# A change to a kernel

A Trainium2 kernel in raw Bass. Each change is traced through the code before it is run; then its result is given, and at the end why.

## The inputs

From the reference program:

~~~python
D_MODEL = 1024
BATCH = 1
SEQ = 512
DEPTH = 1
D_CONV = D_MODEL // 2
CONV_WIDTH = 31
M_INNER = D_MODEL // 2
M_HEADS = 4
M_HEAD_DIM = M_INNER // M_HEADS
QK_CONV_WIDTH = 4
CHUNK = 64
N_GROUPS = 4
E_PER_GROUP = 8
N_EXPERTS = N_GROUPS * E_PER_GROUP
TOP_K = 2
D_EXPERT = D_MODEL // 2
EXPERT_ROWS = 128
RMS_EPS = 1e-6
LN_EPS = 1e-5
IN_WIDTHS = (D_CONV, D_CONV, M_INNER, M_INNER, M_INNER, M_INNER, M_HEADS, M_HEADS, D_MODEL, D_MODEL)
D_IN = 2 * D_CONV + 4 * M_INNER + 2 * M_HEADS + 2 * D_MODEL
DEPTH_2 = 2
N_A_LAYERS = DEPTH_2 // 2
N_B_LAYERS = DEPTH_2 - N_A_LAYERS
A_HEADS = 8
A_DK = 128
A_DV = 128
A_CONV = 4
A_CHUNK = 64
A_QK = A_HEADS * A_DK
A_V = A_HEADS * A_DV
A_IN = 2 * A_QK + 2 * A_V + 2 * A_HEADS
B_HEADS = 16
B_KV_HEADS = 4
B_GROUP = B_HEADS // B_KV_HEADS
B_DH = 64
B_WINDOW = 128
B_BLOCK = 128
FFN_DIM = 2816
FFN_CONV = 3
EPS = 1e-6
_drawn_inputs = setup_inputs
def setup_inputs(seed=0):
    out = dict(first_inputs(seed))
    for name, value in second_inputs(seed + 1).items():
        if name != "x":
            out[name + "_2"] = value
    return out
def setup_inputs(seed=0):
    import zlib
    import numpy as np
    out = dict(_drawn_inputs(seed))
    spreads = {}
    factors = {'g_norm1': 6.671,
     'conv_dw_b': 5.256,
     'conv_ln_g': 8.0,
     'conv_ln_b': 6.669,
     'qk_conv_b': 7.338,
     'm_norm_g': 8.0,
     'g_norm2': 3.239,
     'b_rg': 8.0,
     'b_re': 8.0,
     'kv_norm_2': 3.631,
     'kv_b_2': 3.668,
     'b_norm_2': 6.147,
     'b_b_q_2': 8.0,
     'b_b_o_2': 9.834,
     'f_conv_b_2': 2.992,
     'b_sinks_2': 7.7}
    for name, (base, spread) in spreads.items():
        noise = np.random.default_rng([zlib.crc32(name.encode()), seed]).standard_normal(out[name].shape)
        drawn = base * np.exp(spread * noise) if base else spread * noise
        out[name] = __import__('jax').numpy.asarray(drawn.astype(out[name].dtype))
    for name, factor in factors.items():
        out[name] = (out[name] * factor).astype(out[name].dtype)
    return out
~~~

## The kernel

This version passes the check below. Parts that the changes do not touch are left out, as marked.

~~~python
from contextlib import ExitStack
import numpy as np
import concourse.bass as bass
from concourse import mybir
ALU = mybir.AluOpType
ACT = mybir.ActivationFunctionType
AX = mybir.AxisListType.X
F32 = mybir.dt.float32
F32R = mybir.dt.float32r
I32 = mybir.dt.int32
P = 128
D = 1024
T = 512
KD = D // P
NT = T // P
# ... lines 16 to 19 left out
QTAPS = 4
MH = 4
E = 32
NG = 4
# ... lines 24 to 32 stand in the diff
AH = 16
HD = 64
KVH = 4
FF = 2816
# ... lines 37 to 45 left out
    NVEC += _w
ROWS = [("b_router", NG + E), ("a_gate", 2 * DH), ("kv_b_v", 256), ("sinks", AH)]
ROFF, NROW = {}, 0
for _n, _w in ROWS:
# ... lines 50 to 56 stand in the diff
    NCST += _w
UNITS1 = [f"in{i}" for i in range(10)] + ["conv_out", "m_out", "w_out0", "w_out1"]
UNITS2 = ([f"a_in{i}" for i in range(8)] + ["a_out0", "a_out1"] + [f"up0_{i}" for i in range(FU)]
          + [f"down0_{i}" for i in range(6)] + ["kv", "w_q0", "w_q1", "w_o0", "w_o1"]
# ... lines 61 to 63 left out
UIDX = {n: i for i, n in enumerate(UNITS)}
# ... lines 65 to 100 left out
def build(nc, xt_in, wada, wall, wexp, w_if, w_router, w_ab, vecs, rows, b_if, cst_in, ints, att_bias, out_t):
# ... lines 102 to 105 left out
    with ctx:
# ... lines 107 to 109 left out
        def S(name):
            if name not in sems:
                sems[name] = ctx.enter_context(nc.semaphore(name))
            return sems[name]
        PS = ctx.enter_context(nc.psum_tensor("PS", [P, 8, 512], F32))
# ... lines 115 to 127 left out
        A = sb("A", [P, 59, 512])
# ... lines 129 to 140 left out
        def C(name):
            w = dict(CONSTS)[name]
            return cst[:, COFF[name]:COFF[name] + w]
# ... lines 144 to 146 left out
        ident, ones = C("ident"), C("ones")
# ... lines 148 to 157 left out
        blki = sb("blki", [1, 2 * PAIRS_ALL + 1], I32)
        used_r = [0]
        def carve(*dims):
            n = int(np.prod(dims))
            v = A[:, 48:59, :].rearrange("p a b -> p (a b)")[:, used_r[0]:used_r[0] + n]
            used_r[0] += n
            if len(dims) == 2:
                return v.rearrange("p (a b) -> p a b", b=dims[1])
            if len(dims) == 3:
                return v.rearrange("p (a b c) -> p a b c", b=dims[1], c=dims[2])
            return v
        lg = carve(NT, NG + E)
        rs = [carve(NT) for _ in range(14)]
        r4 = [carve(NT, NG) for _ in range(3)]
# ... lines 172 to 178 stand in the diff
        posi = sb("posi", [P, 2, NT], I32)
        rstdT = sb("rstdT", [P, NT])
        wab = sb("wab", [P, KD, 2 * DH])
# ... lines 182 to 212 left out
        o_sum, o_std = [sb(f"o_{n}", [P, NT, DH]) for n in ("sum", "std")]
        l_sum = [A[:, u, :] for u in (24, 25, 26, 27, 28, 29, 54, 55, 56, 57, 58)] + [rstd[:]] + [A[:, u, :] for u in (24, 25, 26, 27)]
        g_last = ab[:, :, 0:DH]
# ... lines 216 to 226 stand in the diff
                if first <= u and u + n <= first + size:
                    return v[:, u - first:u - first + n, :]
        PRODUCTS = 5
        def m_done(i, step):
            return PRODUCTS * i + (step + 1)
        def rwait(eng, sem, value):
            eng.wait_ge(sem, value)
            eng.sem_inc(S("waits"), 1)
        def doubles(eng):
            eng.wait_ge(S("blocks"), 1)
            return eng.value_load(blki[0:1, 2 * PAIRS_ALL:2 * PAIRS_ALL + 1], min_val=DOUBLES_MIN, max_val=DOUBLES_MAX)
# ... lines 238 to 288 left out
        def _(sp):
# ... lines 290 to 323 left out
            def gate_of(q, j, e):
                sp.dma_start(moe_gate[q][j], e[:, 0].rearrange("a p k n -> p (a k) n")).then_inc(S(f"wg{q}{j}"), 16)
            def up_of(j, e):
                sp.dma_start(moe_up[j], e[:, 1].rearrange("a p k n -> p (a k) n")).then_inc(S(f"wu{j}"), 16)
            def down_of(j, e):
                sp.dma_start(moe_dn[j], e[:, 2].rearrange("a p k n -> p (a k) n")).then_inc(S(f"wd{j}"), 16)
# ... lines 330 to 334 left out
            up_of(1, wexp[1:2])
            sp.wait_ge(S("mm"), UNIT_USED["w_out0"])
            gate_of(1, 0, wexp[2:3])
            sp.wait_ge(S("mm"), UNIT_USED["w_out1"])
            down_of(0, wexp[0:1])
            gate_of(1, 1, wexp[3:4])
            for t in range(NT):
                sp.wait_ge(S("ht_ev"), t + 1)
                sp.dma_start(f_tok[t * P:(t + 1) * P, :], A[:, 40 + 2 * t:42 + 2 * t, :].rearrange("p a b -> p (a b)")).then_inc(S("f_tok"), 16)
            sp.wait_ge(S("logits"), 2)
            down_of(1, wexp[1:2])
# ... lines 346 to 370 stand in the diff
                sp.dma_start(ring[:, u % 2], wall[u]).then_inc(S(f"unit{u % 2}"), 16)
            for j in range(2):
                rwait(sp, S(f"sc{j}"), 32 * n + 16 * NT)
            rwait(sp, S("m_pc"), 2 * PRODUCTS * n)
# ... lines 375 to 379 left out
            def load_up(layer):
# ... lines 381 to 383 left out
                with sp.Fori(0, (FU - 3) // 2) as i:
                    for j in range(2):
                        sp.wait_ge(S("mm"), 8 * i + UNIT_USED[UNITS[u0 + j]])
                        sp.dma_start(ring[:, (u0 + j) % 2], wall[bass.ds(2 * i + u0 + 2 + j, 1)].rearrange("a p k n -> p (a k) n")).then_inc(S(f"unit{(u0 + j) % 2}"), 16)
# ... lines 388 to 406 left out
        def _(pe):
# ... lines 408 to 603 left out
            pe.wait_ge(S("asg"), 1)
            every = asg[2].rearrange("p a b -> p (a b)")
            mm(PS[:, 7, 0:NT * E], ones, every, start=True, stop=True)
            mm(PS[:, 6, 0:NT * E], C("tri_strict"), every, start=True, stop=True).then_inc(S("rank"), 1)
            n = doubles(pe)
            pe.wait_ge(S("ht_ev"), NT)
            def rows_T(count):
                for j in range(2):
                    pe.wait_ge(S(f"xg{j}"), count)
                for k in range(KD):
# ... lines 614 to 620 stand in the diff
                    for j in range(2):
                        last = mm(PS[HALF * j:HALF * (j + 1), bank, :], x_main[:, k // 4, (k % 4) * P + HALF * j:(k % 4) * P + HALF * (j + 1)],
                                  w[j][:, k, :], start=k == 0, stop=k == KD - 1)
                last.then_inc(S("m_pc"), 1)
            rows_T(16)
            with pe.Fori(0, n) as d:
                for q in range(2):
                    for j in range(2):
                        pe.wait_ge(S(f"wg{q}{j}"), 16 * d + 16)
                    pe.wait_ge(S("m_x"), 4 * d + (2 * q + 1))
                    main_of(3, moe_gate[q])
                    for j in range(2):
# ... lines 633 to 654 stand in the diff
                    for j in range(2):
                        pe.wait_ge(S(f"wd{j}"), 32 * d + 16 * (q + 1))
                    for half in range(2):
                        for k in range(4):
                            for j in range(2):
                                last = mm(PS[HALF * j:HALF * (j + 1), 6 + half, :], hT_main[:, k * P + HALF * j:k * P + HALF * (j + 1)],
# ... lines 661 to 672 stand in the diff
                for k in range(KD):
                    last = nc.tensor.transpose(PS[:, k, t * P:(t + 1) * P], A[:, 16 + 2 * t + k // 4, (k % 4) * P:(k % 4 + 1) * P], ident)
                    if t == NT - 1:
# ... lines 676 to 776 left out
            def row_sums(c):
                heads(6 * (c % 2), lambda hd: dl[1][:, c, hd:hd + 1].broadcast_to([P, P]), lambda hd: C("tri_incl")).then_inc(S("d_gc"), 1)
# ... lines 779 to 973 left out
        def _(act):
            a_ = nc.scalar.activation
            chain = [0]
            def link(ins):
                chain[0] += 1
                ins.then_inc(S("act"), 1)
                act.wait_ge(S("act"), chain[0])
# ... lines 981 to 983 left out
            def norm(n, between=()):
# ... lines 985 to 998 left out
                inv_sqrt(token_scale if n == 3 else rstd[:], PS[:, NORM_BANK[n], :], 0, 1.0 / (QUARTER * D if n in GROUPED else D)).then_inc(S("std"), 1)
            act.wait_ge(S("small"), 32)
            act.wait_ge(S("eps"), 5)
            a_(sil_rows[:, :, 0:1], V("c", 0, KD).rearrange("p (a b) -> p a b", b=1), ACT.Silu).then_inc(S("eps"), 1)
            a_(silc[:], V("c", 0, KD), ACT.Silu).then_inc(S("eps"), 1)
            norm(0)
            def ada_rows_out(a):
                act.wait_ge(S("ada_row"), a + 1)
                a_(ada_sums(a), PS[:, ada_bank(a), :], ACT.Copy).then_inc(S("ada_ev"), 1)
            def w_hi_in(p):
                if p < PIECES_IN:
# ... lines 1010 to 1013 left out
                    a_(in_hi(p), ring[:, g % 2, :, j * P:(j + 1) * P], ACT.Copy).then_inc(S("w_hi"), 1)
            for a in range(4):
                ada_rows_out(a)
            for k in range(KD):
                act.wait_ge(S("h"), k + 1)
                a_(x_r[:, k, :], h[:, k, :], ACT.Copy).then_inc(S("h_hi"), 1)
# ... lines 1020 to 1029 left out
            for g in range(10):
                for j in range(4):
# ... lines 1032 to 1036 left out
                    a_(A[:, 4 * g + j, :], PS[:, 4 * (g % 2) + j, :], ACT.Copy if g in (0, 2, 3, 4) else ACT.Sigmoid).then_inc(S("ev_act"), 1)
                    if g == 0 and j == 0:
                        ada_rows_out(5)
                    if p == 36:
                        act.wait_ge(S("gT_mm"), 1)
                        a_(A[:, 16:20, :], PS[:, 0:4, :], ACT.Copy).then_inc(S("ev_act"), 1)
                    if p == 37:
                        for n, m in enumerate(HEAD_ORDER):
                            act.wait_ge(S("qk_cv"), n + 1)
                            a_(A[:, 44 + m, :], A[:, 44 + m, :], ACT.Silu).then_inc(S("qk"), 1)
# ... lines 1047 to 1054 left out
            def out_w_hi(q):
# ... lines 1056 to 1058 left out
                    act.wait_ge(S("mm"), out_tile(q - 4))
                a_(out_hi(q), ring[:, slot, ks, cols], ACT.Copy).then_inc(S("w_hi"), 1)
            def last_w_hi(p):
# ... lines 1062 to 1065 left out
                a_(in_hi(p), ring[:, slot, :, (p % 4) * P:(p % 4 + 1) * P], ACT.Copy).then_inc(S("w_hi"), 1)
            act.wait_ge(S("gT_ev"), 1)
            for hd in range(MH):
# ... lines 1069 to 1071 left out
                for s in range(NT):
# ... lines 1073 to 1075 left out
                    if s < NT - 1:
                        a_(A[:, 52 + s, (s + 1) * P:T], A[:, 0, (s + 1) * P:T], ACT.Exp, bias=bias).then_inc(S("ml_w"), 1)
                if hd == 0:
                    for i in range(CT):
                        act.wait_ge(S("cl_n"), i + 1)
                        a_(A[:, 40 + i, :], A[:, 40 + i, :], ACT.Silu, bias=V("conv_ln_b", i)).then_inc(S("ya_in"), 1)
# ... lines 1082 to 1085 left out
                for i in HEAD_INPUTS[hd]:
                    act.wait_ge(S("ya_in"), i + 1)
                    a_(h_r[:, i, :], A[:, 40 + i, :], ACT.Copy).then_inc(S("h_hi"), 1)
# ... lines 1089 to 1102 left out
            for hd in range(MH):
                out_w_hi(8 + hd)
                act.wait_ge(S("hm"), hd + 1)
                a_(hid_r[:, 16 + hd, :], A[:, 8 + hd, :], ACT.Copy).then_inc(S("h_hi"), 1)
            for q in range(12, 16):
                out_w_hi(q)
            for k in range(KD):
# ... lines 1110 to 1112 left out
                a_(merged_hi(k), A[:, 24 + k, :], ACT.Copy).then_inc(S("h_hi"), 1)
# ... lines 1114 to 1120 left out
            a_(lgT, PS[:, 1, :], ACT.Copy).then_inc(S("rexp"), 1)
            for t in range(NT):
                act.wait_ge(S("ht_mm"), t + 1)
                a_(A[:, 40 + 2 * t:42 + 2 * t, :], PS[:, 2 + 2 * (t % 2):4 + 2 * (t % 2), :], ACT.Copy).then_inc(S("ht_ev"), 1)
            act.wait_ge(S("rg"), 1)
            a_(r4[0], r4[0], ACT.Exp).then_inc(S("rexp"), 1)
            act.wait_ge(S("rg"), 2)
            a_(rs[8], rs[8], ACT.Exp).then_inc(S("rexp"), 1)
            n = doubles(act)
            def rows_out(count):
# ... lines 1131 to 1137 stand in the diff
                    done, turned = 2 * PRODUCTS * d, 8 * d
# ... lines 1139 to 1145 stand in the diff
                    act.wait_ge(S("m_pc"), done + m_done(q, 3))
                    rwait(act, S("sc0"), 32 * d + 16 * (q + NT))
# ... lines 1148 to 1155 stand in the diff
                act.wait_ge(S(f"unit{slot}"), 16 * (u // 2 + 1) if load_count is None else load_count)
                if free_count is not None or u > NU1:
                    act.wait_ge(S("mm"), tile_done(u - 1, j) if free_count is None else free_count)
                a_(w_hi_r[:, :, j * P:(j + 1) * P], ring[:, slot, :, j * P:(j + 1) * P], ACT.Copy).then_inc(S("w_hi"), 1)
            def h_hi(ready, count, src=None, dst=None):
                for k in range(KD):
                    act.wait_ge(S(ready), count - KD + k + 1)
                    a_((h_hi_r if dst is None else dst)[:, k, :], h[:, k, :] if src is None else A[:, src + k, :], ACT.Copy).then_inc(S("h_hi"), 1)
            def x_hi(n, gain_name, first=0, dst=h_hi_r, free=None):
                for k in range(KD):
# ... lines 1166 to 1168 left out
                    a_(dst[:, k, :], x[:, k, :], ACT.Identity, scale=V(gain_name, first + k)).then_inc(S("h_hi"), 1)
# ... lines 1170 to 1177 left out
            def sum_out(i):
# ... lines 1179 to 1181 left out
                a_(l_sum[i], PS[:, 4 * ((i // 4 + 1) % 2) + i % 4, :], ACT.Copy).then_inc(S("l_ev"), 1)
            for m in range(24):
# ... lines 1184 to 1204 left out
                a_(u, u, ACT.Silu).then_inc(S("a_silu"), 1)
# ... lines 1206 to 1217 left out
            for g in (6, 7):
                for j in range(4):
# ... lines 1220 to 1223 left out
                    a_(u, u, ACT.Silu).then_inc(S("ev_act"), 1)
# ... lines 1225 to 1235 left out
            for t in range(NT):
                b = 4 * (t % 2)
                act.wait_ge(S("vk_mm"), 2 * t + 1)
                a_(v_tok[t], heads_of(b), ACT.Copy).then_inc(S("vt"), 1)
                act.wait_ge(S("vk_mm"), 2 * t + 2)
                a_(k_tok[t], heads_of(b + 2), ACT.Copy).then_inc(S("kt"), 1)
# ... lines 1242 to 1257 left out
            a_(inv_t[32:64, :, 32:64], inv_t[32:64, :, 0:32], ACT.Copy).then_inc(S("d_la"), 1)
# ... lines 1259 to 1264 left out
            for c in range(NT):
                act.wait_ge(S("d_lm"), NT + c + 1)
                for lo in (0, 64):
                    a_(inv[c][lo:lo + 32, :, lo + 32:lo + 64], PS[lo:lo + 32, 4 + c, 0:256].rearrange("p (a b) -> p a b", b=32), ACT.Copy, scale=-1.0).then_inc(S("d_la"), 1)
            for c in range(NT):
                act.wait_ge(S("d_lm"), 4 * NT + c + 1)
                a_(kw[:, :, c * P:(c + 1) * P], heads_of(2 * (c % 2)), ACT.Copy, scale=-1.0).then_inc(S("d_la"), 1)
# ... lines 1272 to 1281 left out
            def o_hi(c):
                cols = slice(c * P, (c + 1) * P)
                act.wait_ge(S("o"), 2 * c + 2)
                a_(hid_r[:, 0:DH, cols], h[:, :, cols], ACT.Copy).then_inc(S("h_hi"), 2)
# ... lines 1286 to 1389 left out
        def _(dve):
            chain = [0]
            ts, tt, stt, cp = nc.vector.tensor_scalar, nc.vector.tensor_tensor, nc.vector.scalar_tensor_tensor, nc.vector.tensor_copy
            def link(ins):
                chain[0] += 1
                ins.then_inc(S("dve"), 1)
                dve.wait_ge(S("dve"), chain[0])
# ... lines 1397 to 1522 left out
            def out_w_lo(q):
                slot, ks, cols = out_piece(q)
                dve.wait_ge(S("w_hi"), PIECES_IN + q + 1)
                tt(ring_r[:, slot, ks, cols], ring[:, slot, ks, cols], out_hi(q).bitcast(F32), ALU.subtract).then_inc(S("w_lo"), 1)
            def last_w_lo(p):
                slot, cols = unit_slot(f"w_out{p // 4}"), slice((p % 4) * P, (p % 4 + 1) * P)
                dve.wait_ge(S("w_hi"), PIECES_IN + 16 + p + 1)
                tt(ring_r[:, slot, :, cols], ring[:, slot, :, cols], in_hi(p).bitcast(F32), ALU.subtract).then_inc(S("w_lo"), 1)
            def merged_lo(k):
                dve.wait_ge(S("h_hi"), 2 * KD + k + 1)
                tt(a_r(24 + k)[:, 0, :], A[:, 24 + k, :], merged_hi(k).bitcast(F32), ALU.subtract).then_inc(S("h_lo"), 1)
            def head_weights(hd):
                dve.wait_ge(S("ml_s"), s_scores(hd))
                for s in range(NT):
                    dve.wait_ge(S("ml_w"), 7 * hd + min(2 * s + 2, 7))
                    stt(A[:, 52 + s, s * P:T], score_place(s), float(P) ** -0.5, A[:, 52 + s, s * P:T], ALU.mult, ALU.mult).then_inc(S("ml_p"), 1)
# ... lines 1539 to 1547 left out
            for hd in range(MH):
# ... lines 1549 to 1552 left out
                for i in HEAD_INPUTS[hd]:
                    dve.wait_ge(S("h_hi"), KD + i + 1)
                    tt(h_hi_r[:, 2 + i, :], A[:, 40 + i, :], h_r[:, i, :].bitcast(F32), ALU.subtract).then_inc(S("h_lo"), 1)
# ... lines 1556 to 1558 left out
                dve.wait_ge(S("mm"), out_tile(q))
# ... lines 1560 to 1569 left out
            for hd in range(MH):
                dve.wait_ge(S("ml_mu"), hd + 1)
                stt(A[:, 8 + hd, :], PS[:, 4 + hd, :], -1.0 / P, A[:, 8 + hd, :], ALU.mult, ALU.add).then_inc(S("ml_d"), 1)
# ... lines 1573 to 1580 left out
            for hd in range(MH):
                dve.wait_ge(S("h_hi"), KD + CT + hd + 1)
                tt(hid_r[:, 8 + hd, :], A[:, 8 + hd, :], hid_r[:, 16 + hd, :].bitcast(F32), ALU.subtract).then_inc(S("h_lo"), 1)
# ... lines 1584 to 1630 left out
            tt(both[:], ident[:, 0:NG + E], ident[:, HALF:HALF + NG + E], ALU.add).then_inc(S("eps"), 1)
# ... lines 1632 to 1635 left out
            tt(r4[0], lg[:, :, 0:NG], b3(rs[0], NG), ALU.subtract).then_inc(S("rg"), 1)
# ... lines 1637 to 1647 left out
            first_of(r8[4], r8[3], rs[4], "iota8", EPG, r8[1])
            tt(rs[8], rs[4], rs[3], ALU.subtract).then_inc(S("rg"), 1)
            for c in range(2):
                link(tt(four(asg[c]), over_g(r8[2 + 2 * c]), over_e(r4[1]), ALU.mult))
            tt(asg[2], asg[0], asg[1], ALU.add).then_inc(S("asg"), 1)
            def by_expert(v):
                return v.rearrange("p (a b) -> p a b", a=1).broadcast_to([P, NT, E])
            dve.wait_ge(S("rank"), 1)
            in_tile, rank = (PS[:, b, 0:NT * E].rearrange("p (a b) -> p a b", b=E) for b in (7, 6))
            link(nc.vector.memset(asg[5][:, 0, :], 0.0))
            link(cp(asg[5][:, 1, :], in_tile[:, 0, :]))
            for t in range(1, NT):
# ... lines 1660 to 1676 stand in the diff
                link(nc.vector.tensor_reduce(rs[9 + c], asg[4], AX, ALU.add))
                cp(posi[:, c, :], rs[9 + c]).then_inc(S("posi"), 1)
            pend = er[4][0:1, :].rearrange("p (a b) -> p a b", a=1).broadcast_to([1, MORE, E])
            link(tt(blk[0:1], pend, C("iotab")[0:1, :].rearrange("p (a b) -> p a b", b=1).broadcast_to([1, MORE, E]), ALU.is_le))
# ... lines 1681 to 1687 stand in the diff
            link(nc.vector.tensor_reduce(rs[1], r4[0], AX, ALU.add))
            link(nc.vector.reciprocal(rs[2], rs[1]))
            link(ts(rs[5], rs[8], 1.0, None, ALU.add))
            link(nc.vector.reciprocal(rs[6], rs[5]))
            link(tt(wtok[:, 0, :], rs[6], rs[2], ALU.mult))
# ... lines 1693 to 1699 stand in the diff
                for q in range(2):
                    dve.wait_ge(S("m_sg"), 4 * d + (2 * q + 1))
# ... lines 1702 to 1710 stand in the diff
                cols = slice(j * P, (j + 1) * P)
                tt(ring_r[:, slot, :, cols], ring[:, slot, :, cols], w_hi_r[:, :, cols].bitcast(F32), ALU.subtract).then_inc(S("w_lo"), 1)
            for j in range(4):
                w_lo(NU1, j)
            dve.wait_ge(S("small2"), 112)
            link(cp(wab_hi, wab[:]))
            link(tt(wab_lo, wab[:], wab_hi.bitcast(F32), ALU.subtract))
            for t in range(NT):
# ... lines 1719 to 1722 left out
                stt(yy, y2[:, 0:D], wtok[:, 0, t:t + 1], yy, ALU.mult, ALU.add).then_inc(S("y_sum"), 1)
            def a_lo(k):
                dve.wait_ge(S("h_hi"), KD * (1 + MIX_SETS) + k + 1)
                stt(h_r[:, k, :], x[:, k, :], gm[:, 0, k:k + 1], h_hi_r[:, k, :].bitcast(F32), ALU.mult, ALU.subtract).then_inc(S("h_lo"), 1)
            for k in range(KD):
                dve.wait_ge(S("yT"), k + 1)
                stt(x[:, k, :], PS[:, k, :], mod[:, 40 + k:41 + k], x[:, k, :], ALU.mult, ALU.add).then_inc(S("xt"), 1)
# ... lines 1730 to 1735 left out
            def h_lo(src=None):
                for k in range(KD):
                    dve.wait_ge(S("h_hi"), KD * h_sets[0] + k + 1)
                    v, r, top = (h[:, k, :], h_r[:, k, :], h_hi_r[:, k, :]) if src is None else (A[:, src + k, :], top_r[:, k, :], hb_hi_r[:, k, :])
                    tt(r, v, top.bitcast(F32), ALU.subtract).then_inc(S("h_lo"), 1)
                h_sets[0] += 1
            def x_lo(split, ks, gain_name, first=0, dst=h_r, top=h_hi_r, free=None):
                for k in ks:
# ... lines 1744 to 1746 left out
                    stt(dst[:, k, :], x[:, k, :], V(gain_name, first + k), top[:, k, :].bitcast(F32), ALU.mult, ALU.subtract).then_inc(S("h_lo"), 1)
# ... lines 1748 to 1757 left out
            cp(ab_rows, PS[0:2 * DH, 4, :]).then_inc(S("ab_ev"), 1)
# ... lines 1759 to 1766 left out
            for m in range(24):
# ... lines 1768 to 1774 left out
                if m == 8:
# ... lines 1776 to 1781 left out
                    stt(dl[1][:], dl[1][:], -1.0, glast[:].rearrange("p (a b) -> p a b", a=1).broadcast_to([P, NT, DH]), ALU.mult, ALU.mult).then_inc(S("g"), 1)
# ... lines 1783 to 1789 left out
                if m in (20, 21):
                    for i in range(4 * (m - 20), 4 * (m - 20) + 4):
                        dve.wait_ge(S("l_r"), i + 1)
                        stt(A[:, i, :], A[:, i, :], float(P) ** -0.5, l_sum[i], ALU.mult, ALU.mult).then_inc(S("l_n"), 1)
# ... lines 1794 to 1811 left out
            cp(dl[2][:], PS[:, 7, 0:32].rearrange("p (a b) -> p a b", b=DH)).then_inc(S("gc"), 1)
# ... lines 1813 to 1824 left out
            for c in range(NT):
# ... lines 1826 to 1828 left out
                cp(dl[5][:, c, :], attn[c][:, :, P - 1]).then_inc(S("d_dl"), 1)
# ... lines 1830 to 1895 left out
            def ffn(layer, g_up, g_dn):
# ... lines 1897 to 1900 left out
                def unit(u, par, i):
                    done = [0]
                    def flink(ins):
                        done[0] += 1
                        ins.then_inc(S("dve_f"), 1)
                        dve.wait_ge(S("dve_f"), LINKS * u + (LINKS * FU * layer + done[0]))
                    for j in range(4):
# ... lines 1908 to 1918 left out
                        stt(t[:, 2:T], z[:, 0:T - 2], col("f_conv_w", 3 * layer * 2 * FT), t[:, 2:T], ALU.mult, ALU.add).then_inc(S("ev_dve"), 1)
# ... lines 1920 to 1925 left out
                def hidden(tiles):
                    for t in tiles:
                        dve.wait_ge(S("f_hi"), FT * layer + t + 1)
                        tt(hid_r[:, t, :], A[:, t, :], hidden_hi(t).bitcast(F32), ALU.subtract).then_inc(S("f_lo"), 1)
# ... lines 1930 to 1952 left out
            for j in range(4):
# ... lines 1954 to 1957 left out
                if j < 2:
                    link(tt(A[:, 8 + j, :], src, rstd[:], ALU.mult))
                    ts(A[:, 8 + j, :], A[:, 8 + j, :], V("kv_b", j), None, ALU.add).then_inc(S("ev_dve"), 1)
                else:
                    if j == 2:
                        dve.wait_ge(S("rT_mm"), 1)
                        cp(rstdT[:], PS[:, 3, 0:NT]).then_inc(S("rT"), 1)
                        dve.wait_ge(S("rT"), 1)
                    for t in range(2 * j - 4, 2 * j - 2):
                        part = slice(256 * (t % 2), 256 * (t % 2) + 256)
# ... lines 1968 to 1971 left out
            for m in range(2):
                for j in range(4):
# ... lines 1974 to 1977 left out
                    ts(A[:, 4 * m + j, :], A[:, 4 * m + j, :], V("b_b_q", 4 * m + j), float(HD) ** -0.5, ALU.add, ALU.mult).then_inc(S("ev_dve"), 1)
            def maxima(u):
# ... lines 1980 to 1993 left out
                ts(sm[0][:, j, :], sm[3][:, j, :], -1.0, None, ALU.mult).then_inc(S("at_m"), 1)
                tt(sm[2][:, j, :], sink, sm[3][:, j, :], ALU.subtract).then_inc(S("at_m"), 1)
# ... lines 1996 to 2001 left out
            def block_lo(b):
                cols = slice(b * P, (b + 1) * P)
                dve.wait_ge(S("h_hi"), KD * h_sets[0] + 2 * (b + 1))
                tt(h_r[:, :, cols], h[:, :, cols], h_hi_r[:, :, cols].bitcast(F32), ALU.subtract).then_inc(S("h_lo"), 2)
# ... lines 2006 to 2028 left out
        def _(pool):
# ... lines 2030 to 2032 left out
            for t in range(NT):
                for c in range(2):
                    pool.indirect_dma_start(slots, bass.IndirectOffsetOnAxis(ap=posi[:, c, t:t + 1], axis=0),
                                            tok[:, 2 * t + c, :], None).then_inc(S(f"sc{c}"), 16)
            n = doubles(pool)
# ... lines 2038 to 2044 stand in the diff
                pool.indirect_dma_start(xg[j].rearrange("p a b -> p (a b)"), None, f_tok,
                                        bass.IndirectOffsetOnAxis(ap=idx[0:rows_of[j], q, j, 0:1], axis=0), bounds_check=T - 1,
                                        oob_is_err=False).then_inc(S(f"xg{j}"), 16)
            for j in range(2):
                places(0, 0, j)
            for j in range(2):
                rwait(pool, S(f"idx{j}"), 16)
                gather(0, j)
                places(1, 1, j)
            with pool.Fori(0, n) as d:
                for q in range(2):
                    for j in range(2):
                        rwait(pool, S(f"idx{j}"), 32 * d + 16 * (q + 2))
                        rwait(pool, S("m_tr"), 8 * d + (4 * q + j + 1))
                        gather(1 - q, j)
                    for j in range(2):
                        rwait(pool, S(f"sc{j}"), 32 * d + 16 * (q + NT - 1))
                        nc.gpsimd.tensor_copy(sidx[0:rows_of[j], q, j, :], idx[0:rows_of[j], q, j, :]).then_inc(S("sidx"), 1)
                    rwait(pool, S("sidx"), 4 * d + (2 * q + 2))
                    for j in range(2):
                        places(2 * d + (q + 2), q, j)
                    for j in range(2):
                        rwait(pool, S(f"m_y{j}"), 2 * d + (q + 2))
# ... lines 2068 to 2070 left out
            for j in range(2):
                rwait(pool, S(f"xg{j}"), 32 * n + 16)
                rwait(pool, S(f"idx{j}"), 32 * n + 32)
# ... lines 2074 to 2090 left out
def pack(I):
# ... lines 2092 to 2138 left out
               f_conv_b=g["f_conv_b_2"], final_norm=g["final_norm_2"])
    vecs = np.concatenate([feat(np.ascontiguousarray(src[n])) for n, _ in VECS], 1)
    assert vecs.shape == (P, NVEC)
    rows = np.concatenate([g["b_rg"][0], g["b_re"][0], g["a_dt_bias_2"][0], g["a_A_log_2"][0], g["kv_b_2"][256:], g["b_sinks_2"][0]])
# ... lines 2143 to 2153 stand in the diff
    ints = np.concatenate([tokens, none], 1).astype(np.int32)
    dist = p + P - np.arange(2 * P)[None, :]
    slopes = 2.0 ** (-8.0 * np.arange(1, AH + 1, dtype=np.float32) / AH)
    ok = (dist >= 0) & (dist < P)
    att = np.where(ok[:, None, :], -slopes[None, :, None] * dist[:, None, :], NEG).astype(np.float32)
    xt = np.ascontiguousarray(g["x"][0].T.reshape(KD, P, T).transpose(1, 0, 2))
    return dict(xt_in=xt, wada=wada, wall=wall, wexp=we, w_if=wif, w_router=np.ascontiguousarray(wr), w_ab=np.ascontiguousarray(wab),
                vecs=vecs, rows=rows, b_if=np.ascontiguousarray(g["b_if"].reshape(8, 1)), cst_in=cst, ints=ints, att_bias=att)
# ... lines 2162 to 2171 left out
~~~

## The check

Each version is built for the chip and then run in the instruction-level simulator with its race detector on. The run must end, and the outputs must be finite and agree with the reference within bounds. A version can fail by a data race, a semaphore race, a deadlock, NaN or inf, wrong values, a read of memory that it has not written, or a refusal by the build. The simulator fills memory that was never written with NaN and refuses most reads of bytes that still belong to an earlier tile. The race detector takes semaphore waits and drains, with what follows from them, as order. Queue order serves between TensorE's matmuls and transposes, except in the row-tile case below; on another engine it does not order a compute instruction's write after an earlier compute instruction's read, whatever the distance. It also counts as data races, when nothing orders them, two engines on one PSUM bank and 32-partition quadrant, reads included; two matmuls from different row tiles of one tiling mode into one bank and quadrant; and two Pool instructions in which different Q7 cores both read or both write the same 16 partitions, the cores being counted from each operand's start partition. A wait on an engine's compute instruction covers its earlier compute instructions. Most reads of SBUF or PSUM bytes last written under another tensor's name are refused, padding included.

## Change 1, to the kernel above

~~~diff
--- before.py
+++ after.py
@@ -24,9 +24,10 @@
 EPG = 8
 HALF, QUARTER = 64, 32
 CAP = HALF + QUARTER
-PAIR_ROWS = 2 * CAP
+PAIR_ROWS = 2 * HALF + QUARTER
 PAIRS = E // 2
-MORE = 2 * T // (CAP + 1)
+FIXED = 2
+MORE = 2 * (2 * T // (CAP + 1 + HALF + 1))
 PAIRS_ALL = PAIRS + MORE
 SLOT_COLS = -(-(PAIRS_ALL + 2) * PAIR_ROWS // P)
 DH = 8
@@ -50,7 +51,7 @@
     ROFF[_n] = NROW
     NROW += _w
 CONSTS = [("ident", P), ("ones", P), ("after", P), ("tri_strict", P), ("tri_incl", P),
-          ("iota4", NG), ("iota8", EPG), ("iotab", MORE), ("iotae", E), ("slot0", E), ("slot1", E), ("slot2", E)]
+          ("iota4", NG), ("iota8", EPG), ("iotab", MORE), ("iotap", E), ("slot0", E), ("slot2", E)]
 COFF, NCST = {}, 0
 for _n, _w in CONSTS:
     COFF[_n] = NCST
@@ -172,7 +173,7 @@
         r8 = [carve(NT, EPG) for _ in range(5)]
         asg = [carve(NT, E) for _ in range(6)]
         lgT = rstd[:]
-        er = [carve(E) for _ in range(6)]
+        er = [carve(E) for _ in range(8)]
         blk = carve(MORE, E)
         blkf = carve(MORE + 1)
         assert used_r[0] <= 11 * 512
@@ -216,11 +217,11 @@
         token_scale = A[:, 23, :]
         moe_up, moe_dn = [A[:, 0:8], A[:, 32:40]], [A[:, 24:32], h[:]]
         moe_gate = [[A[:, 8:16], A[:, 16:24]], [ring[:, 0], ring[:, 1]]]
-        xg = [A[:, 40:42, :], A[0:HALF, 42:44, :]]
-        x_main, x_rest = A[:, 44:46, :], A[:, 46, :]
-        hid_main, hid_rest = A[:, 47, :], A[0:HALF, 48, :]
-        hT_main, hT_rest = A[:, 49, :], A[:, 50, 0:4 * HALF]
-        yb = [A[:, 51:53, :], A[0:HALF, 53:55, :]]
+        xg = [A[:, 40:42, :], A[0:QUARTER, 42:44, :]]
+        x_main, x_rest = A[:, 44:46, :], A[:, 46, 0:KD * QUARTER]
+        hid_main, hid_rest = A[:, 47, :], A[0:HALF, 48, 0:256]
+        hT_main, hT_rest = A[:, 49, :], A[:, 50, 0:2 * HALF]
+        yb = [A[:, 51:53, :], A[0:QUARTER, 53:55, :]]
         DOUBLES_MIN, DOUBLES_MAX = PAIRS // 2, -(-PAIRS_ALL // 2)
         def a_r(u, n=1):
             for first, size, v in ((0, FT, hid_r), (22, 8, hb_hi_r), (30, 8, w_hi_r), (38, 8, h_hi_r), (46, 13, top_r)):
@@ -346,25 +347,33 @@
             for j in range(2):
                 sp.wait_ge(S("m_pc"), m_done(0, 2))
                 up_of(j, wexp[2 + j:3 + j])
-            for j in range(2):
-                sp.wait_ge(S("m_pc"), m_done(0, 4))
-                down_of(j, wexp[2 + j:3 + j])
             n = doubles(sp)
-            def expert(i, j):
-                e = sp.value_load(blki[0:1, bass.ds(2 * i + j, 1)], min_val=0, max_val=E - 1)
-                return wexp[bass.ds(e, 1)]
+            def experts(pair):
+                return [wexp[bass.ds(sp.value_load(blki[0:1, bass.ds(2 * pair + j, 1)], min_val=0, max_val=E - 1), 1)] for j in range(2)]
+            def downs(es):
+                for j in range(2):
+                    down_of(j, es[j])
+            def gates(q, es):
+                for j in range(2):
+                    gate_of(q, j, es[j])
+            def ups(es):
+                for j in range(2):
+                    up_of(j, es[j])
             with sp.Fori(1, n) as d:
-                for q in range(2):
-                    es = [expert(2 * d + q, j) for j in range(2)]
-                    rwait(sp, S("m_pc"), 2 * PRODUCTS * d + m_done(q - 2, 2))
-                    for j in range(2):
-                        gate_of(q, j, es[j])
-                    rwait(sp, S("m_pc"), 2 * PRODUCTS * d + m_done(q - 1, 2))
-                    for j in range(2):
-                        up_of(j, es[j])
-                    rwait(sp, S("m_pc"), 2 * PRODUCTS * d + m_done(q - 1, 4))
-                    for j in range(2):
-                        down_of(j, es[j])
+                done = 2 * PRODUCTS * d
+                before, first, second = experts(2 * d - 1), experts(2 * d), experts(2 * d + 1)
+                gates(0, first)
+                rwait(sp, S("m_pc"), done + m_done(-2, 4))
+                downs(before)
+                rwait(sp, S("m_pc"), done + m_done(-1, 2))
+                ups(first)
+                gates(1, second)
+                rwait(sp, S("m_pc"), done + m_done(-1, 4))
+                downs(first)
+                rwait(sp, S("m_pc"), done + m_done(0, 2))
+                ups(second)
+            rwait(sp, S("m_y1"), 2 * n)
+            downs(experts(2 * n - 1))
             rwait(sp, S("m_sg"), 4 * n)
             sp.dma_start(wab[:], w_ab).then_inc(S("small2"), 16)
             for u in range(NU1, NU1 + 2):
@@ -614,7 +623,7 @@
                     last = nc.tensor.transpose(PS[:, k // 4, (k % 4) * P:(k % 4 + 1) * P], xg[0][:, k // 4, (k % 4) * P:(k % 4 + 1) * P], ident)
                 last.then_inc(S("m_tr"), 1)
                 for k in range(KD):
-                    last = nc.tensor.transpose(PS[:, 2, k * HALF:(k + 1) * HALF], xg[1][:, k // 4, (k % 4) * P:(k % 4 + 1) * P], ident[0:HALF, 0:HALF])
+                    last = nc.tensor.transpose(PS[:, 2, k * QUARTER:(k + 1) * QUARTER], xg[1][:, k // 4, (k % 4) * P:(k % 4 + 1) * P], ident[0:QUARTER, 0:QUARTER])
                 last.then_inc(S("m_tr"), 1)
             def main_of(bank, w):
                 for k in range(KD):
@@ -633,22 +642,20 @@
                         pe.wait_ge(S(f"wu{j}"), 32 * d + 16 * (q + 1))
                     main_of(4, moe_up)
                     pe.wait_ge(S("m_x"), 4 * d + (2 * q + 2))
-                    pe.wait_ge(S("m_y1"), 2 * d + (q + 1))
                     for k in range(KD):
-                        for part, w in enumerate((moe_gate[q], moe_up)):
-                            for j in range(2):
-                                r = HALF * part + QUARTER * j
-                                last = mm(PS[r:r + QUARTER, 5, :], x_rest[:, k * HALF + QUARTER * j:k * HALF + QUARTER * (j + 1)], w[j][:, k, :],
-                                          start=k == 0, stop=k == KD - 1)
+                        for t in range(4):
+                            w = (moe_gate[q], moe_up)[t // 2][0]
+                            last = mm(PS[QUARTER * t:QUARTER * (t + 1), 5, 0:256], x_rest[:, k * QUARTER:(k + 1) * QUARTER],
+                                      w[:, k, 256 * (t % 2):256 * (t % 2 + 1)], start=k == 0, stop=k == KD - 1)
                     last.then_inc(S("m_pc"), 1)
                     pe.wait_ge(S("m_h"), 4 * d + (2 * q + 1))
                     for k in range(4):
                         last = nc.tensor.transpose(PS[:, 3, k * P:(k + 1) * P], hid_main[:, k * P:(k + 1) * P], ident)
                     last.then_inc(S("m_tr"), 1)
                     rows_T(32 * d + 16 * (q + 2))
-                    pe.wait_ge(S("m_h"), 4 * d + (2 * q + 2))
-                    for k in range(4):
-                        last = nc.tensor.transpose(PS[:, 4, k * P:(k + 1) * P], A[:, 48, k * P:(k + 1) * P], ident)
+                    rwait(pe, S("m_h"), 4 * d + (2 * q + 2))
+                    for k in range(2):
+                        last = nc.tensor.transpose(PS[:, 4, k * HALF:(k + 1) * HALF], hid_rest[:, k * P:(k + 1) * P], ident[0:HALF, 0:HALF])
                     last.then_inc(S("m_tr"), 1)
                     pe.wait_ge(S("m_ht"), 2 * d + (q + 1))
                     pe.wait_ge(S("m_y0"), 2 * d + (q + 1))
@@ -661,12 +668,12 @@
                                           moe_dn[j][:, 4 * half + k, :], start=k == 0, stop=k == 3)
                     last.then_inc(S("m_pc"), 1)
                     pe.wait_ge(S("m_hr"), 2 * d + (q + 1))
+                    pe.wait_ge(S("m_y1"), 2 * d + (q + 1))
                     for k in range(4):
-                        for half in range(2):
-                            for j in range(2):
-                                r = HALF * half + QUARTER * j
-                                last = mm(PS[r:r + QUARTER, 5, :], hT_rest[:, k * HALF + QUARTER * j:k * HALF + QUARTER * (j + 1)],
-                                          moe_dn[j][:, 4 * half + k, :], start=k == 0, stop=k == 3)
+                        at = HALF * (k % 2) + QUARTER * (k // 2)
+                        for t in range(4):
+                            last = mm(PS[QUARTER * t:QUARTER * (t + 1), 5, 256:512], hT_rest[:, at:at + QUARTER],
+                                      moe_dn[0][:, 4 * (t // 2) + k, 256 * (t % 2):256 * (t % 2 + 1)], start=k == 0, stop=k == 3)
                     last.then_inc(S("m_pc"), 1)
             for t in range(NT):
                 pe.wait_ge(S("y_sum"), t + 1)
@@ -1131,7 +1138,7 @@
                 act.wait_ge(S("m_tr"), count)
                 a_(x_main, PS[:, 0:2, :], ACT.Copy).then_inc(S("m_x"), 1)
                 act.wait_ge(S("m_tr"), count + 1)
-                a_(x_rest, PS[:, 2, :], ACT.Copy).then_inc(S("m_x"), 1)
+                a_(x_rest, PS[:, 2, 0:KD * QUARTER], ACT.Copy).then_inc(S("m_x"), 1)
             rows_out(1)
             with act.Fori(0, n) as d:
                 for q in range(2):
@@ -1139,7 +1146,7 @@
                     act.wait_ge(S("m_pc"), done + m_done(q, 0))
                     a_(hid_main, PS[:, 3, :], ACT.Silu).then_inc(S("m_sg"), 1)
                     act.wait_ge(S("m_pc"), done + m_done(q, 2))
-                    a_(hid_rest, PS[0:HALF, 5, :], ACT.Silu).then_inc(S("m_sg"), 1)
+                    a_(hid_rest, PS[0:HALF, 5, 0:256], ACT.Silu).then_inc(S("m_sg"), 1)
                     act.wait_ge(S("m_tr"), turned + (4 * q + 3))
                     a_(hT_main, PS[:, 3, :], ACT.Copy).then_inc(S("m_ht"), 1)
                     rows_out(turned + (4 * q + 4))
@@ -1148,8 +1155,8 @@
                     a_(yb[0], PS[:, 6:8, :], ACT.Copy).then_inc(S("m_y0"), 1)
                     act.wait_ge(S("m_pc"), done + m_done(q, 4))
                     rwait(act, S("sc1"), 32 * d + 16 * (q + NT))
-                    for half in range(2):
-                        last = a_(yb[1][:, half, :], PS[HALF * half:HALF * (half + 1), 5, :], ACT.Copy)
+                    for t in range(4):
+                        last = a_(yb[1][:, t // 2, 256 * (t % 2):256 * (t % 2 + 1)], PS[QUARTER * t:QUARTER * (t + 1), 5, 256:512], ACT.Copy)
                     last.then_inc(S("m_y1"), 1)
             def w_hi(u, j, load_count=None, free_count=None, slot=None):
                 slot = u % 2 if slot is None else slot
@@ -1660,17 +1667,27 @@
                 link(tt(asg[5][:, t + 1, :] if t + 1 < NT else er[0], asg[5][:, t, :], in_tile[:, t, :], ALU.add))
             link(tt(asg[5], asg[5], rank, ALU.add))
             rank = asg[5]
-            link(ts(er[1], er[0], float(CAP), None, ALU.is_gt))
-            for rows_in in range(CAP + PAIR_ROWS, T, PAIR_ROWS):
-                link(stt(er[1], er[0], float(rows_in), er[1], ALU.is_gt, ALU.add))
+            place = er[2].rearrange("p (a b) -> p a b", b=2)
+            count = er[0].rearrange("p (a b) -> p a b", b=2)
+            link(tt(place[:, :, 0], count[:, :, 1], count[:, :, 0], ALU.is_gt))
+            link(nc.vector.memset(place[:, 0:FIXED, 0], 0.0))
+            link(ts(place[:, :, 1], place[:, :, 0], -1.0, 1.0, ALU.mult, ALU.add))
+            link(ts(er[6], er[2], -float(QUARTER), float(CAP), ALU.mult, ALU.add))
+            link(tt(er[7], er[0], er[6], ALU.subtract))
+            link(ts(er[1], er[7], 0.0, None, ALU.is_gt))
+            for rows_in in range(PAIR_ROWS, T - HALF, PAIR_ROWS):
+                link(stt(er[1], er[7], float(rows_in), er[1], ALU.is_gt, ALU.add))
             link(nc.vector.memset(er[3], 1.0))
             link(nc.vector.tensor_tensor_scan(er[4], er[3], er[1], 0.0, ALU.mult, ALU.add))
             link(tt(er[5], er[4], er[1], ALU.subtract))
             link(stt(er[5], er[5], float(PAIR_ROWS), C("slot2"), ALU.mult, ALU.add))
-            link(tt(asg[3], rank, by_expert(C("slot0")), ALU.add))
-            link(stt(asg[4], rank, float(HALF), by_expert(C("slot1")), ALU.is_ge, ALU.mult))
+            link(stt(er[5], er[2], -float(QUARTER), er[5], ALU.mult, ALU.add))
+            link(stt(er[3], er[2], float(HALF), C("slot0"), ALU.mult, ALU.add))
+            link(tt(asg[3], rank, by_expert(er[3]), ALU.add))
+            link(ts(asg[4], rank, float(HALF), float(HALF), ALU.is_ge, ALU.mult))
             link(tt(asg[3], asg[3], asg[4], ALU.add))
-            link(stt(asg[4], rank, float(CAP), by_expert(er[5]), ALU.is_ge, ALU.mult))
+            link(tt(asg[4], rank, by_expert(er[6]), ALU.is_ge))
+            link(tt(asg[4], asg[4], by_expert(er[5]), ALU.mult))
             link(tt(asg[3], asg[3], asg[4], ALU.add))
             for c in range(2):
                 link(tt(asg[4], asg[3], asg[c], ALU.mult))
@@ -1681,7 +1698,7 @@
             link(nc.vector.tensor_reduce(blkf[0:1, 0:MORE], blk[0:1], AX, ALU.add))
             link(ts(blkf[0:1, 0:MORE], blkf[0:1, 0:MORE], float(E - 1), None, ALU.min))
             link(ts(blkf[0:1, MORE:MORE + 1], er[4][0:1, E - 1:E], 0.5, DOUBLES_MIN + 0.25, ALU.mult, ALU.add))
-            link(cp(blki[0:1, 0:E], C("iotae")[0:1, :]))
+            link(tt(blki[0:1, 0:E], C("iotap")[0:1, :], er[2][0:1, :], ALU.add))
             link(cp(blki[0:1, E:2 * PAIRS_ALL].rearrange("p (a b) -> p a b", b=2), blkf[0:1, 0:MORE].rearrange("p (a b) -> p a b", b=1).broadcast_to([1, MORE, 2])))
             cp(blki[0:1, 2 * PAIRS_ALL:2 * PAIRS_ALL + 1], blkf[0:1, MORE:MORE + 1]).then_inc(S("blocks"), 1)
             dve.wait_ge(S("rexp"), 3)
@@ -1693,7 +1710,6 @@
             link(tt(wtok[:, 1, :], wtok[:, 0, :], rs[8], ALU.mult))
             nc.vector.memset(dl[5][:], 0.0).then_inc(S("m_y0"), 1)
             nc.vector.memset(dl[4][:], 0.0).then_inc(S("m_y1"), 1)
-            nc.vector.memset(A[HALF:P, 48, :], 0.0)
             link(tt(gm[:, 0, :], V("g_final", 0, KD), V("a_norm", 0, KD), ALU.mult))
             n = doubles(dve)
             with dve.Fori(0, n) as d:
@@ -1702,9 +1718,9 @@
                     dve.wait_ge(S("m_pc"), 2 * PRODUCTS * d + m_done(q, 1))
                     tt(hid_main, hid_main, PS[:, 4, :], ALU.mult).then_inc(S("m_h"), 1)
                     dve.wait_ge(S("m_sg"), 4 * d + (2 * q + 2))
-                    tt(hid_rest, hid_rest, PS[HALF:P, 5, :], ALU.mult).then_inc(S("m_h"), 1)
+                    tt(hid_rest, hid_rest, PS[HALF:P, 5, 0:256], ALU.mult).then_inc(S("m_h"), 1)
                     dve.wait_ge(S("m_tr"), 8 * d + (4 * q + 6))
-                    cp(hT_rest.rearrange("p (a b) -> p a b", b=HALF), PS[:, 4, :].rearrange("p (a b) -> p a b", b=P)[:, :, 0:HALF]).then_inc(S("m_hr"), 1)
+                    cp(hT_rest, PS[:, 4, 0:2 * HALF]).then_inc(S("m_hr"), 1)
             def w_lo(u, j, count=None, slot=None):
                 slot = u % 2 if slot is None else slot
                 dve.wait_ge(S("w_hi"), split_count(u, j) if count is None else count)
@@ -2038,7 +2054,7 @@
             for c in range(2):
                 pool.wait_ge(S(f"sc{c}"), 16 * NT)
             pool.wait_ge(S("f_tok"), 16 * NT)
-            rows_of = (P, HALF)
+            rows_of = (P, QUARTER)
             def places(i, q, j):
                 pool.dma_start(idx[0:rows_of[j], q, j, :], slots[bass.ds(PAIR_ROWS * i + P * j, rows_of[j]), :]).then_inc(S(f"idx{j}"), 16)
             def gather(q, j):
@@ -2143,11 +2159,10 @@
     p, f = np.arange(P)[:, None], np.arange(P)[None, :]
     zero = np.zeros((P, 1), np.float32)
     e = np.arange(E)
-    slot0 = PAIR_ROWS * (e // 2) + HALF * (e % 2)
-    slot1 = P - HALF + (QUARTER - HALF) * (e % 2)
-    slot2 = PAIR_ROWS * PAIRS - CAP - slot0 - slot1
+    slot0 = PAIR_ROWS * (e // 2)
+    slot2 = PAIR_ROWS * PAIRS - CAP - HALF - slot0
     cst = np.concatenate([np.eye(P), np.ones((P, P)), np.where(f < p, NEG, 0.0), (p < f) * 1.0, (p <= f) * 1.0,
-                          zero + np.arange(NG), zero + np.arange(EPG), zero + np.arange(MORE), zero + np.arange(E), zero + slot0, zero + slot1, zero + slot2], 1).astype(np.float32)
+                          zero + np.arange(NG), zero + np.arange(EPG), zero + np.arange(MORE), zero + 2 * (e // 2), zero + slot0, zero + slot2], 1).astype(np.float32)
     t = np.arange(P)[:, None, None] + P * np.arange(NT)[None, :, None] + 0 * np.arange(2)[None, None, :]
     tokens = np.stack([t, 2 * t + np.arange(2)], -1).reshape(P, -1)
     none = np.tile(np.array([T, 2 * T], np.int64), (P, SLOT_COLS))
~~~

### Trace

1. The diff, hunk by hunk.
- Constants: `PAIR_ROWS` 192 to 160, `FIXED` 2, `MORE` 10 to 12, and with them `PAIRS_ALL` and `SLOT_COLS`.
- `CONSTS`: `iotae` becomes `iotap`, and `slot1` goes.
- `er` grows from 6 to 8 carved rows.
- Views: `xg[1]`, `x_rest`, `hid_rest`, `hT_rest` and `yb[1]` shrink.
- SP: expert loads are reordered (`wg`, `wu`, `wd`, `m_pc`, `m_y1`).
- PE: the row transposes into bank 2 narrow. The rest products become four column tiles in bank 5, gate/up in columns 0:256 and down in 256:512. The `m_y1` wait moves.
- ACT: copies of banks 2 and 5 narrow.
- DVE: new placement arithmetic, `blki` by place, the tile 48 memset removed, narrower rest operations.
- Pool: `rows_of` becomes (128, 32). `pack`: new slot constants.

2. Sizes. `MORE = 2*(1024//162) = 12`, `PAIRS_ALL = 28`, and `SLOT_COLS = ceil(30*160/128) = 38`, so 4864 rows. The last `places` has i = 2*13+1+2 = 29 and ends at 4640+128+32 = 4800, inside. Can more than 12 overflow blocks occur? A free pair needs 97 rows for one block or 97+65 = 162 for two. A fixed pair can give one block for 65. Two fixed at 65 leave 894, which is five times 162 plus 84, for 2+10 = 12. One fixed at 65 leaves 959, for 10 plus one at 97, again 12. Closed. The largest excess, 448, needs 3 blocks, and `range(160, 448, 160)` gives thresholds 160 and 320 besides 0.

3. Slot arithmetic. For place 0, `er[6]` = 96. Rank 64 goes to 160p+64+64 = 160p+128. Rank 96 adds `er[5]` = 160*prev+2560-160-160p, giving 2560+160*prev. For place 1, `er[6]` = 64; rank 64 gives 64+64+64+160p+(2560-160-160p-32) = 2560 with prev 0. Both land at the start of an overflow block. `blki[2k]` is 2k+place, so the larger expert comes first, and each entry matches its place. `er[3]` is overwritten only after the linked scan has used it. Values close.

4. SP order. At d=1, `gates(0, first)` follows the earlier waits for `m_done(0, 2)` = 3, when gate 0 has been read. For later trips, the previous trip ended on `done + m_done(0, 2)`. `downs(before)` waits for 10d-5, the end of pair 2d-2, and `downs(first)` waits for 10d, the end of pair 2d-1. The trailing `rwait(sp, S("m_y1"), 2 * n)` counts the memset plus 2n-1 pairs, so pair 2n-2 is out before its down weights are replaced. Total down loads are 1+2(n-1)+1 = 2n, which meets the last `wd` value of 32n. Pair 1 uses fixed places, so its pre-loaded gate and up weights agree with `blki`.

5. The rest layout. Gate column halves sit in quadrants 0 and 1, up halves in quadrants 2 and 3. `hid_rest` is [64, 256]. Transposing k=0 puts hidden chunks 0 and 2 at columns 0 and 32, and k=1 puts chunks 1 and 3 at 64 and 96. `at = HALF*(k%2)+QUARTER*(k//2)` reads 0, 64, 32, 96 for k = 0..3, which is right. The removed memset of `A[HALF:P, 48]` is not missed, since the new transpose reads only 64 partitions. Each tile t has its own quadrant, so a `start` clears nothing belonging to another t. Gate/up and down groups in bank 5 are closed one after the other.

6. The moved `m_y1` wait: does bank 5 stay safe between pairs? Pair 0, d=0, q=0: PE finishes the down-rest product into `PS[..., 5, 256:512]` and raises `m_pc` to 5. ACT waits for 5 and `sc1`, then runs four copies from `PS[..., 5, 256:512]` to `yb[1]`, the last raising `m_y1` to 2.

7. PE meanwhile enters pair 1. Its waits are `wg1j`, `m_x >= 3`, `wuj`, then `m_x >= 4`. ACT raised `m_x` to 3 and 4 in `rows_out` of pair 0, before its copies of `yb`. Banks 3 and 4 are filled, then `mm(PS[QUARTER * t:..., 5, 0:256], ...)` begins. The old `pe.wait_ge(S("m_y1"), 2*d+(q+1))`, with value 2 here, stood exactly before it; now it stands only before the down-rest product.

8. Could a weight wait supply that order? The wait `wu` for pair 1 comes from SP after `m_pc` of `m_done(0, 2)` only. `wg1j` was loaded before the loop. In later trips SP waits in the loop are on `m_pc`, raised by PE itself. None carries ACT's bank 5 reads. The columns are disjoint, but the PSUM page of the Trainium skill says a TensorE write and a ScalarE read in one bank and quadrant collide even at disjoint columns. This is an unordered bank conflict on all four quadrants.

9. The same moved wait also guarded SBUF. The carved scratch starts at tile 48: `lg` takes columns 0:144, `rs` 144:200, `r4` 200:248. After `blocks`, DVE still reads and writes `rs[1]`, `rs[2]`, `rs[5]`, `rs[6]`, `rs[8]` and reads `r4[0]`, and raises `m_y1` by a memset only afterwards. Formerly PE waited for `m_y1 >= 1` before product 3, so ACT's Silu into tile 48, which waits for `m_pc >= 3`, followed those operations.

10. Now the first `a_(hid_rest, PS[0:HALF, 5, 0:256], ACT.Silu)` writes `A[0:64, 48, 0:256]` with only `m_pc >= 3`. PE reached 3 through `blocks`, `xg`, `wg`, `wu` and `m_x`. DVE's work before `blocks` is covered; the `wtok` chain is not. `m_h`, `m_y0` and `m_y1` are all awaited by PE after product 3. This is a second unordered pair, ACT write against DVE reads and writes, possible from the first trip.

11. Remaining places. `rows_T` into banks 0 to 2 still follows `m_x` values. Bank 4's transpose waits for `m_h` 4d+2q+2, after DVE has read bank 4. Pool's row counts match the [32] views.

12. Weighing: arithmetic, slots and load counts hold. Both faults come from the shifted `m_y1` wait. The tile 48 overlap is met in pair 0 and the bank 5 conflict at pair 1; neither has a wait that orders it, so the race detector should report a data race before any value is compared.

Verdict before the run: it fails with a data race (chance of passing: 4 in 100).

### Result

The version failed with a data race.

~~~text
RaceCondition: Single-core race (core 0)
WRITE(A) without proper synchronization with prior op READ(A) which is DVE instruction #505, but this WRITE is only synchronized with DVE instructions through #499.
Prior Instruction I-10870 : DVE TensorTensor wait:S[dve]>=276 out=[dt.float32@wtok_set+4:[[8, 128], [1, 4]]] in=[dt.float32@wtok_set:[[8, 128], [1, 4]], dt.float32@A_set+24752:[[30208, 128], [1, 4]]] op=AluOpType.mult  update:S[dve]++1
Current Instruction I-8386 : ACT Activation wait:S[m_pc]>=R[Activation_tmp_8383] out=[dt.float32@A_set+24576:[[30208, 64], [1, 256]]] in=[dt.float32@PS_set+2560:[[4096, 64], [1, 256]], 0, 1, 0] func=ActivationFunctionType.Silu  update:S[m_sg]++1
~~~

## Trying a fix

Step 10 found this: the ACT Silu into `hid_rest` (A_set+24576) waits only on `m_pc`, while DVE #505 reads `rs[8]` at A_set+24752. The moved `m_y1` wait caused it. Restoring that wait before the rest gate/up product also closes step 8's bank 5 conflict.

~~~diff
--- before.py
+++ after.py
@@ -643,4 +643,5 @@
                     main_of(4, moe_up)
                     pe.wait_ge(S("m_x"), 4 * d + (2 * q + 2))
+                    pe.wait_ge(S("m_y1"), 2 * d + (q + 1))
                     for k in range(KD):
                         for t in range(4):
@@ -669,5 +670,4 @@
                     last.then_inc(S("m_pc"), 1)
                     pe.wait_ge(S("m_hr"), 2 * d + (q + 1))
-                    pe.wait_ge(S("m_y1"), 2 * d + (q + 1))
                     for k in range(4):
                         at = HALF * (k % 2) + QUARTER * (k // 2)
~~~

The first `m_y1` increment follows the `wtok` chain on DVE, so product 3 and the Silu behind it now follow those reads. Later values put ACT's bank 5 copies before the next pair's writes. ACT copies pair i-1 without anything from product 3 of pair i, so no cycle appears. The reordered loads and new slot arithmetic never ran to the end; a hidden fault there remains the main risk. Chance of passing: 87 in 100.

The patched version passed the check.

The patched version passed the check, which bears out step 10's pair and the forecast's no-cycle argument; it was not run on a chip. ACT's copies also wait for `sc1`, whose increments after the first `NT` stand in left-out lines, so for that wait the no-cycle argument rests on the run. The patch is a cure: one wait returns to its old place and the rest of the change stays. The overlap it takes away, of the next pair's rest gate/up product with ACT's `yb[1]` copies, is the bank 5 conflict of step 8.

## Why change 1 failed

The deciding rule is the checker's: between two engines it takes only semaphore waits and drains, with what follows from them, as order. Before the change, the `m_y1` wait at value 1 was met by a memset after the `wtok` chain, and a wait on an engine's compute instruction covers its earlier compute instructions. By the code a chip could compute token weights from an overwritten `rs[8]`. For bank 5, the Trainium skill's PSUM page calls such an overlap a hardware collision with wrong data.

The trace in hindsight. The forecast before the first run was right, and by the real cause. Steps 9 and 10 decided it: they name the tile 48 overlap, the `wtok` chain and the Silu that follows `m_pc >= 3`.

Step 3 says "so the larger expert comes first", which is false for two pairs: the memset of `place[:, 0:FIXED, 0]` keeps index order in pairs 0 and 1 whatever their counts. Step 9 lists `rs[8]` among what DVE "still reads and writes" after `blocks`; the printed lines there read it without writing it.

Step 8's bank 5 conflict is real by the code, but no message showed it, since the check stopped earlier. In the patched version pair 1 waits for `m_y1` 2 before product 3, so the conflict is gone.

To carry over. When a wait is moved, list everything that the increments it counts cover, including setup work before the loop that shares SBUF with loop buffers, and see that some wait still orders each access that needs it. Then check PSUM by bank and quadrant, since disjoint columns do not separate two engines.
